# A change to a kernel

A Trainium2 kernel in raw Bass. Each change is traced through the code before it is run; then its result is given, and at the end why.

## The inputs

From the reference program:

~~~python
D_MODEL = 1024
BATCH = 1
SEQ = 1024
DEPTH = 1
MIX_WIDTH = D_MODEL
C_CONV = MIX_WIDTH // 2
CONV_HEADS = 8
C_POOL = MIX_WIDTH - C_CONV
POOL_WINDOWS = (2, 4, 8, 16)
N_POOL_GROUPS = len(POOL_WINDOWS)
POOL_GROUP = C_POOL // N_POOL_GROUPS
CONV_K = 31
D_FF = ((8 * D_MODEL // 3 + 255) // 256) * 256
D_PLE = 256
EPS = 1e-6
kernel_name = "hybrid_conformer_conv_multiscale_pool_block"
_drawn_inputs = setup_inputs
def setup_inputs(seed: int = 0) -> dict:
    key = jax.random.key(seed)
    ks = jax.random.split(key, 20)
    L, D = DEPTH, D_MODEL
    n = lambda k, shape, fan: jax.random.normal(k, shape, jnp.float32) * (fan ** -0.5)
    gain = lambda k, shape: 1.0 + 0.05 * jax.random.normal(k, shape, jnp.float32)
    return {
        "x": jax.random.normal(ks[0], (BATCH, SEQ, D), jnp.float32),
        "p": jax.random.normal(ks[1], (DEPTH, BATCH, SEQ, D_PLE), jnp.float32),
        "g_mix": gain(ks[2], (L, D)),
        "w_in": n(ks[3], (L, D, 2 * C_CONV + C_POOL), D),
        "conv_w": n(ks[4], (L, CONV_K, C_CONV), CONV_K),
        "conv_b": 0.02 * jax.random.normal(ks[5], (L, C_CONV), jnp.float32),
        "ln_g": gain(ks[6], (L, C_CONV)),
        "ln_b": 0.02 * jax.random.normal(ks[7], (L, C_CONV), jnp.float32),
        "pool_w": n(ks[8], (L, N_POOL_GROUPS, POOL_GROUP, POOL_GROUP), POOL_GROUP),
        "pool_scale": gain(ks[9], (L, C_POOL)),
        "w_out": n(ks[10], (L, MIX_WIDTH, D), MIX_WIDTH),
        "g_ffn": gain(ks[11], (L, D)),
        "w_gate_up": n(ks[12], (L, D, 2 * D_FF), D),
        "w_down": n(ks[13], (L, D_FF, D), D_FF),
        "g_ple_gate": gain(ks[14], (L, D)),
        "w_ple_gate": n(ks[15], (L, D, D), D),
        "w_ple_up": n(ks[16], (L, D_PLE, D), D_PLE),
        "g_ple_post": gain(ks[17], (L, D)),
        "g_final": gain(ks[18], (D,)),
    }
def setup_inputs(seed=0):
    import zlib
    import numpy as np
    out = dict(_drawn_inputs(seed))
    spreads = {}
    factors = {'conv_b': 3.937, 'ln_b': 8.0, 'g_ple_gate': 8.0, 'g_ple_post': 3.139}
    for name, (base, spread) in spreads.items():
        noise = np.random.default_rng([zlib.crc32(name.encode()), seed]).standard_normal(out[name].shape)
        drawn = base * np.exp(spread * noise) if base else spread * noise
        out[name] = __import__('jax').numpy.asarray(drawn.astype(out[name].dtype))
    for name, factor in factors.items():
        out[name] = (out[name] * factor).astype(out[name].dtype)
    return out
~~~

## The kernel

This version passes the check below. Parts that the changes do not touch are left out, as marked.

~~~python
import math
from contextlib import ExitStack
import numpy as np
import concourse.bass as bass
from concourse import mybir
F32, F32R, BF16 = mybir.dt.float32, mybir.dt.float32r, mybir.dt.bfloat16
ALU, ACT = mybir.AluOpType, mybir.ActivationFunctionType
P = 128
EPS = 1e-6
BANK = 512
HEADPAD = 16
DMA = 16
def hybrid_block(nc, x, p, g_mix, w_in, conv_w, conv_b, ln_g, ln_b, pool_w, pool_scale, w_out,
                 g_ffn, w_gate_up, w_down, g_ple_gate, w_ple_gate, w_ple_up, g_ple_post,
                 g_final, out):
    SEQ, D = x.shape[1], x.shape[2]
# ... lines 17 to 21 left out
    TT = SEQ // P
    KD = D // P
# ... lines 24 to 26 left out
    HT = TT // HALVES
# ... lines 28 to 32 left out
    assert (SEQ, D, C, KD, KC, KP, GROUPS, HALVES) == (1024, 1024, 512, 8, 4, 2, 4, 2)
    assert F == NCH * 2 * P
    x_v = x[0].rearrange("(t p) d -> t p d", p=P)
    out_v = out[0].rearrange("(t p) d -> t p d", p=P)
# ... lines 37 to 43 left out
    e_dram = nc.dram_tensor("e_scratch", (TT, P, D), F32, kind="Internal").ap()
    x1_dram = nc.dram_tensor("x1_scratch", (TT, P, D), F32, kind="Internal").ap()
    in_dram = nc.dram_tensor("in_scratch", (7, PAIRS, P, BANK), F32, kind="Internal").ap()
    with ExitStack() as ctx:
        place, free_from = {}, [1152]
        assert nc.sbuf_base <= free_from[0]
        def sb(name, shape, dt=F32):
            place[name] = free_from[0]
            free_from[0] += -(-math.prod(shape[1:]) * (2 if dt == BF16 else 4) // 32) * 32
            return nc.alloc_sbuf_tensor_at(name, shape, dt, offset=place[name])
        def over(name, shape, of, skip=0, dt=F32):
            return nc.alloc_sbuf_tensor_at(name, shape, dt, offset=place[of] + skip)
        def sem(name):
            return ctx.enter_context(nc.semaphore(name))
        resid = sb("resid", [P, KC * UW + KC * SEQ])
        xres = resid[:, 0:TT * D].rearrange("p (t d) -> p t d", t=TT)
        u_all = resid[:, 0:KC * UW].rearrange("p (c s) -> p c s", c=KC)
        conv_o = resid[:, KC * UW:KC * UW + KC * SEQ].rearrange("p (c s) -> p c s", c=KC)
        act_hi = sb("act_hi", [P, KD, SEQ], F32R)
        act_lo = sb("act_lo", [P, KD, SEQ], F32R)
        ws_hi = sb("ws_hi", [P, 4, 1024], F32R)
        ws_lo = sb("ws_lo", [P, 4, 1024], F32R)
        bs_hi = sb("bs_hi", [P, 4, 1024], F32R)
        bs_lo = sb("bs_lo", [P, 4, 1024], F32R)
        raw = sb("raw", [P, 4, 1024])
        raw_b = sb("raw_b", [P, 2, 1024])
        wide = sb("wide", [P, 4, SEQ + HEADPAD])
        scr = sb("scr", [P, 3, 1024])
        gain = sb("gain", [P, D])
        junk = sb("junk", [P, 1024], BF16)
        ident = sb("ident", [P, P])
        convw = sb("convw", [P, KC * 32])
        cvec = sb("cvec", [P, 4 * KC])
        qscale = sb("qscale", [P, GROUPS])
        convb, lng, lnb, pscale = (cvec[:, KC * n:KC * (n + 1)] for n in range(4))
# ... lines 79 to 85 stand in the diff
        lrs = sb("lrs", [P, TT])
        ps = ctx.enter_context(nc.psum_tensor("ps", [P, 8, BANK], F32))
        u_bytes = 4 * KC * UW
        gtmp = over("gtmp", [P, 8, BANK], "resid")
        s4 = over("s4", [P, 4, BANK], "resid", u_bytes)
        in_s = over("in_s", [P, 4, BANK], "resid", u_bytes)
        wa_hi = over("wa_hi", [P, 2, BANK], "resid", u_bytes + 8192, F32R)
        wa_lo = over("wa_lo", [P, 2, BANK], "resid", u_bytes + 12288, F32R)
        wc_hi = over("wc_hi", [P, 3, BANK], "scr", 0, F32R)
        wc_lo = over("wc_lo", [P, 3, BANK], "scr", 6144, F32R)
        keep = over("keep", [P, 32, BANK], "act_hi")
        ring_hi = [over(f"ring_hi{e}", [P, 2, BANK], "raw_b" if e == 2 else "wide", 8192 * (e % 2), F32R)
                   for e in range(3)]
        ring_lo = [over(f"ring_lo{e}", [P, 2, BANK], "raw_b" if e == 2 else "wide", 8192 * (e % 2) + 4096, F32R)
                   for e in range(3)]
        def s1(m):
            return (gain[:, 0:BANK] if m == 3 else scr[:, 2, 0:BANK]).rearrange("p (k s) -> p k s", k=4)
        def a21(m):
            return (gain[:, BANK:2 * BANK] if m == 3 else scr[:, 2, BANK:2 * BANK]).rearrange("p (k s) -> p k s", k=4)
        s2, s3 = wide[:, :, 0:BANK], wide[:, :, BANK:2 * BANK]
        def quarter(bank):
            return ps[:, bank, :].rearrange("p (k s) -> p k s", k=4)
# ... lines 108 to 110 left out
        def pair(b):
            return ps[:, b:b + 2, :].rearrange("p a b -> p (a b)")
# ... lines 113 to 122 left out
        out_stored = [sem(f"out_stored{j}") for j in range(2)]
# ... lines 124 to 126 left out
        ss_ok = sem("ss_ok")
        ms_ok = sem("ms_ok")
        rs_ok = sem("rs_ok")
# ... lines 130 to 132 left out
        act_lo_ok = sem("act_lo_ok")
# ... lines 134 to 224 left out
        rows_added = sem("rows_added")
        pg_hi = sem("pg_hi")
        pg_lo = sem("pg_lo")
        pg_mm = sem("pg_mm")
        gate_ok = sem("gate_ok")
        eg_ok = sem("eg_ok")
# ... lines 231 to 236 stand in the diff
        S_B, S_PLE, S_V, S_WOQ, S_WOU = 4, 8, 10, 14, 18
        V_STRIPE, V_GROUP = (2, 0, 3, 1), (3, 2, 1, 0)
        AB = [(0, c) for c in range(KC)] + [(1, c) for c in (2, 3, 0, 1)]
        PG_BANK = (6, 0, 2)
        WO_BANK = (0, 2, 6, 2, 6, 2, 6, 2)
        LN_BANK = ((6, 7, 6, 7), (4, 5, 0, 1))
# ... lines 243 to 251 left out
        def ab_at(c):
            return (ws_hi, ws_lo, 2 * c) if c < 2 else (bs_hi, bs_lo, 2 * (c - 2))
        def q_place(s):
            return wide[:, s, 0:SEQ]
        def sigmoid_b(n):
            return wide[:, 3, HEADPAD + (n % 2) * BANK:HEADPAD + (n % 2 + 1) * BANK]
        def sig_place(n):
# ... lines 259 to 265 stand in the diff
        def x_tile(t, norm):
            return xres[:, (t, t % 4, EVEN_ODD[t])[min(norm, 2)], :]
        HEAD = ((0, 1), (0, 2), (1, 1), (1, 2), (0, 6), (0, 5), (0, 7), (0, 3), (0, 4),
                (1, 6), (1, 5), (1, 7), (1, 3), (1, 4))
        ORDER = HEAD + tuple((q, i) for q in range(2, QUADS) for i in (1, 2, 6, 5, 7, 3, 4))
        def d_done(q, i):
            return ORDER.index((q, i)) + 1
# ... lines 273 to 320 left out
        def xn_place(n):
            return scr[:, (n - 2 * TT) % 3 if n >= 2 * TT else n % 2, :]
        def cols_stripe(w, m):
            return w[:, m, :].rearrange("p (k n) -> p k n", k=KD)
        block = ctx.enter_context(nc.Block())
        @block.sync
        def _(sp):
            def load_gain(g):
                sp.dma_start(gain[:, :], g.partition_broadcast(P)).then_inc(gain_in, DMA)
            def load_cols(view, lo, hi):
                for j, first in enumerate((lo, hi)):
                    sp.dma_start(raw[:, 2 * j:2 * j + 2, :].rearrange("p a (b n) -> p (a b) n", n=256),
                                 view[:, :, bass.ds(first, 256)]).then_inc(raw_in[j], DMA)
            def load_pair(half, signals):
                for j, first in enumerate((0, C)):
                    piece = raw[:, 2 * j:2 * j + 2, :].rearrange("p a (b n) -> p (a b) n", n=256)
                    sp.dma_start(piece[:, :, half * P:(half + 1) * P],
                                 w_in_v[:, :, first + half * P:first + (half + 1) * P]).then_inc(signals[j], DMA)
# ... lines 339 to 348 left out
            sp.dma_start(scr[0:TAPS, 2, 0:C], conv_w[0]).then_inc(const_in, DMA)
            for n, src in enumerate((conv_b, ln_g, ln_b, pool_scale)):
                sp.dma_start(scr[KC * n:KC * (n + 1), 2, C:C + P], src[0].rearrange("(c p) -> c p", p=P))\
# ... lines 352 to 356 left out
            sp.dma_start(raw_b[:, :, :].rearrange("p a (t d) -> p (a t) d", d=DP), p_v).then_inc(rawb_in, DMA)
# ... lines 358 to 362 left out
            sp.dma_start(raw_b[:, :, :], w_pu_v).then_inc(rawb_in, DMA)
# ... lines 364 to 366 left out
            for t in range(TT):
                sp.wait_ge(e_ok, t + 1)
                sp.dma_start(e_dram[t], raw_b[:, t % 2, :]).then_inc(e_stored[t % 2], DMA)
# ... lines 370 to 373 left out
            for t in range(2):
                sp.wait_ge(e_stored[t], DMA * (TT // 2))
                load_x(t, raw_b[:, t, :])
# ... lines 377 to 385 left out
            for t in range(TT):
                sp.wait_ge(rows_added, 2 * (t + 1))
                sp.dma_start(x1_dram[t], xres[:, t % 4, :]).then_inc(x1_stored[t % 4], DMA)
                if t + 2 < TT:
                    load_x(t + 2, raw_b[:, t % 2, :])
            def store_in(form, j, src):
                sp.dma_start(in_dram[form, j], src).then_inc(in_stored[form], DMA)
            def store_pair(j):
                sp.wait_ge(in1_ok, 2 * j + 2)
                store_in(2, j, gate_place(1, 1))
                for n, form in enumerate((3, 5, 4, 6)):
# ... lines 397 to 432 left out
            for n in range(4, STEPS):
# ... lines 434 to 440 left out
                if n in PG_LOAD:
# ... lines 442 to 444 left out
                    sp.dma_start(scr[:, k % 3, :], w_pg_v[:, k, :]).then_inc(pg_in, DMA)
# ... lines 446 to 448 left out
            def load_e(t):
                sp.dma_start(e_place(t), e_dram[EVEN_ODD[t]]).then_inc(e_in[t], DMA)
            sp.wait_ge(ed_mm, 4 * (STEPS - 2))
            load_e(0)
            load_e(1)
            sp.dma_start(raw_b[:, 0, :], g_ple_post[0].partition_broadcast(P)).then_inc(gfin_in, DMA)
            sp.dma_start(raw_b[:, 1, :], g_final.partition_broadcast(P)).then_inc(gfin_in, DMA)
            for t in range(2, TT - 2):
                load_e(t)
# ... lines 458 to 467 stand in the diff
        def _(pool):
            def rms(n, ready, ms_done, done, k_ready, k=None):
                k = k or k_ready
                pool.wait_ge(ready, k_ready)
                pool.tensor_scalar(ss[:, n:n + 1], ss[:, n:n + 1], 1.0 / D, EPS, ALU.mult, ALU.add)\
                    .then_inc(ms_done, 1)
                pool.wait_ge(ms_done, k)
                pool.tensor_tensor(rs[:, n:n + 1], ss[:, n:n + 1], neg_half[:, :], ALU.pow).then_inc(done, 1)
            def lo(dst, src, hi, done):
                pool.tensor_tensor(dst, src, hi.bitcast(F32), ALU.subtract).then_inc(done, 1)
            def split_cols(m, n, hi=ws_hi, lo_=ws_lo, at=None):
                pool.wait_ge(w_hi, n)
                at = m if at is None else at
                lo(cols_stripe(lo_, at), cols_of(raw, m), cols_stripe(hi, at), w_lo)
# ... lines 482 to 485 left out
            pool.memset(neg_half[:, :], -0.5).then_inc(tables_ok, 1)
# ... lines 487 to 490 left out
            def norm_1(t):
                rms(t, ss_ok, ms_ok, rs_ok, t + 1)
# ... lines 493 to 503 left out
            pool.memset(wide[:, :, 0:HEADPAD], 0.0).then_inc(tables_ok, 1)
            pool.wait_ge(tables_ok, N_TABLES)
            def gate_u(n):
# ... lines 507 to 509 left out
                pool.tensor_tensor(u, u, sigmoid_b(n), ALU.mult).then_inc(u_ok, 1)
            def sum_taps(j):
                pool.wait_ge(taps_in, j + 1)
                if j < KC:
                    pool.tensor_tensor(scr[:, 2, :], scr[:, 2, :], wide[:, 0, HEADPAD:], ALU.add).then_inc(taps_more, 1)
                    pool.wait_ge(taps_more, j + 1)
                pool.tensor_tensor(gain[:, :], gain[:, :], scr[:, 2, :], ALU.add).then_inc(taps_sum, 1)
            def p_low(k):
                pool.wait_ge(p_copied, 2 * (k + 1))
                lo(bs_lo[:, k, :], wide[:, 1, HEADPAD:], bs_hi[:, k, :], p_lo_ok)
# ... lines 520 to 534 left out
            for r in range(KP):
                split_row(raw_b, r, bs_hi[:, 2 + r, :], bs_lo[:, 2 + r, :], S_PLE + r + 1)
            gate_u(6)
            for s in range(2):
                split_cols(V_STRIPE[s], S_V + s + 1, at=s)
            sum_taps(KC)
            gate_u(7)
            for s in range(2, 4):
                split_cols(V_STRIPE[s], S_V + s + 1, at=s)
            steps = [0]
            def window(s):
                g = V_GROUP[s]
                src = wide[:, 3 * (s % 2), :]
                pool.wait_ge(v_ev, s + 1)
                for j in range(g + 1):
                    dst, sh = wide[:, 1 + j % 2, :], 1 << j
# ... lines 551 to 553 left out
                    pool.tensor_tensor(dst[:, HEADPAD:], src[:, HEADPAD:],
                                       src[:, HEADPAD - sh:HEADPAD + SEQ - sh], ALU.add).then_inc(win_step, 1)
# ... lines 556 to 559 left out
                first = src[:, HEADPAD:HEADPAD + (2 << g)]
                pool.tensor_tensor(first, first, head[:, g, 0:2 << g], ALU.mult).then_inc(head_ok, 1)
                pool.wait_ge(head_ok, s + 1)
                pool.wait_ge(wv_ok, s + 1)
                pool.tensor_tensor(scr[:, s % 2, :], src[:, HEADPAD:], scr[:, s % 2, :], ALU.subtract)\
                    .then_inc(pooled_ok, 1)
                pool.wait_ge(pooled_ok, s + 1)
            def pooled_low(s):
                pool.wait_ge(pooled_hi, s + 1)
                lo(ws_lo[:, s, :], scr[:, s % 2, :], ws_hi[:, s, :], pooled_lo)
            def q_low(s):
                k = KC + V_GROUP[s]
                pool.wait_ge(q_copied, 2 * (s + 1))
                lo(act_lo[:, k, :], q_place(s), act_hi[:, k, :], q_lo_ok)
            def ln_rs(first, end):
                pool.wait_ge(var_ok, end)
                for t in range(first, end):
                    pool.tensor_tensor(lrs[:, t:t + 1], mv[:, t, 1:2], neg_half[:, :], ALU.pow).then_inc(lrs_ok, 1)
# ... lines 578 to 588 left out
            lo(act_lo[:, 2, BANK:2 * BANK], pw_raw[:, :], act_hi[:, 2, BANK:2 * BANK], pw_lo_ok)
# ... lines 590 to 600 left out
            for j, k in enumerate((2, 3, 0, 1)):
                split_row(raw, k, bs_hi[:, k, :], bs_lo[:, k, :], S_WOU + j + 1)
            def norm_2(t):
                rms(TT + t, ss_ok, ms_ok, rs_ok, TT + t + 1)
            def lo_b(q):
                pool.wait_ge(wb_hi, q + 1)
                hi_, lo_ = (bs_hi[:, 2, :], bs_lo[:, 2, :]) if q % 2 else \
                    (wa_hi[:, :, :].rearrange("p a s -> p (a s)"), wa_lo[:, :, :].rearrange("p a s -> p (a s)"))
                lo(lo_, raw[:, 2 * (q % 2), :], hi_, wb_lo)
            def lo_t12(q):
                pool.wait_ge(t12_hi, q + 1)
                lo(bs_lo[:, 3, :], raw_b[:, 0, :], bs_hi[:, 3, :], t12_lo)
# ... lines 613 to 615 left out
            def lo_t34(q):
# ... lines 617 to 620 left out
                lo(wc_lo[:, 0:2, :].rearrange("p a s -> p (a s)"), raw_b[:, 1, :],
# ... lines 622 to 641 left out
            def e_rms(t):
                rms(4 * TT + t, e_sq, e_ms, e_rs, t + 1)
            def times_post(t):
                pool.wait_ge(e_sq, t + 1)
                if t == 0:
                    pool.wait_ge(gfin_in, 2 * DMA)
                e = e_place(t)
                pool.tensor_tensor(e, e, raw_b[:, 0, :], ALU.mult).then_inc(eg_ok, 1)
            for t in range(TT):
                rms(2 * TT + t, ss_ok, ms_ok, rs_ok, 2 * TT + t + 1)
# ... lines 652 to 667 stand in the diff
                act.activation(dst, src, ACT.Copy, scale=scale).then_inc(done, 1)
            def split_cols(m, raw_count, dst=ws_hi, at=None, signal=None):
                act.wait_ge((signal or raw_in)[m % 2], raw_count)
                copy(cols_stripe(dst, m if at is None else at), cols_of(raw, m), w_hi)
            def split_row(r, dst, raw_count):
                act.wait_ge(raw_in[r // 2], raw_count)
# ... lines 674 to 682 stand in the diff
                for j in range(2):
                    act.wait_ge(turned, 2 * n + j + 1)
                    if n == 2 * TT:
                        act.wait_ge(d_mm, len(ORDER))
                    copy(act_hi[:, 4 * j:4 * j + 4, t * P:(t + 1) * P],
                         ps[:, turn_bank(norm, t) + j, :].rearrange("p (k s) -> p k s", k=4), act_hi_ok)
# ... lines 689 to 691 left out
            def evac_ab(n):
# ... lines 693 to 699 left out
                act.activation(u_all[:, c, PAD + h * BANK:PAD + (h + 1) * BANK], ps[:, b, :], ACT.Copy)
                act.activation(sigmoid_b(n), ps[:, b + 1, :], ACT.Sigmoid)\
                    .then_inc(ab_ev, 1)
            def first_taps(j):
# ... lines 704 to 711 left out
                for k in range(OWN[j]):
                    dst = (gain, scr[:, 2, :], wide[:, 0, HEADPAD:])[k // 2]
                    ins = act.activation(dst[:, (k % 2) * BANK:(k % 2 + 1) * BANK],
                                         u_all[:, c, k + h * BANK:k + (h + 1) * BANK],
                                         ACT.Identity if k == 0 else ACT.Copy, scale=convw[:, c * 32 + k:c * 32 + k + 1],
                                         **({"bias": convb[:, c:c + 1]} if k == 0 else {}))
                ins.then_inc(taps_in, 1)
            def copy_p(k):
# ... lines 720 to 722 left out
                act.activation(wide[:, 1, HEADPAD:], pair(6), ACT.Copy).then_inc(p_copied, 1)
                copy(bs_hi[:, k, :], pair(6), p_copied)
# ... lines 725 to 761 left out
            for r in range(KP):
                copy(bs_hi[:, 2 + r, :], raw_b[:, r, :], w_hi)
            evac_ab(6)
            act.wait_ge(ab_mm, 7)
            for s in range(2):
                split_cols(V_STRIPE[s], 3 * DMA, at=s)
            first_taps(4)
            evac_ab(7)
            for s in range(2, 4):
                split_cols(V_STRIPE[s], 3 * DMA, at=s)
            def evac_v(s):
# ... lines 773 to 777 left out
                copy(wide[:, 3 * (s % 2), HEADPAD:], pair(2 * (s % 2)), v_ev)
            def window_v(s):
# ... lines 780 to 782 left out
                copy(scr[:, s % 2, :], wide[:, 3 * (s % 2), HEADPAD:], wv_ok, scale=float(2 << V_GROUP[s]))
            def pooled_high(s):
                act.wait_ge(pooled_ok, s + 1)
                act.wait_ge(v_mm, s + 1)
                copy(ws_hi[:, s, :], scr[:, s % 2, :], pooled_hi)
            def scale_shift(n):
# ... lines 789 to 792 left out
                act.activation(sig_place(n), ps[:, b, :], ACT.Sigmoid, bias=lnb[:, c:c + 1], scale=lng[:, c:c + 1])
                act.activation(ps[:, b, :], ps[:, b, :], ACT.Identity, bias=lnb[:, c:c + 1],
                               scale=lng[:, c:c + 1]).then_inc(y_ok, 1)
            def mix_high(n):
# ... lines 797 to 800 left out
                copy(act_hi[:, c, h * BANK:(h + 1) * BANK], ps[:, SILU_BANK[n], :], mix_hi_ok)
            def evac_e(t):
# ... lines 803 to 805 left out
                copy(raw_b[:, t % 2, :], pair(2 * (t % 2)), e_ok)
            def evac_q(s):
                g = V_GROUP[s]
                act.wait_ge(q_mm, s + 1)
                act.activation(q_place(s), pair(6), ACT.Copy, scale=qscale[:, g:g + 1]).then_inc(q_copied, 1)
                copy(act_hi[:, KC + g, :], pair(6), q_copied, scale=qscale[:, g:g + 1])
# ... lines 812 to 818 left out
            pooled_high(0)
# ... lines 820 to 822 left out
            pooled_high(1)
# ... lines 824 to 827 left out
            mix_high(1)
            act.wait_ge(pw_in, DMA)
            copy(act_hi[:, 2, BANK:2 * BANK], pw_raw[:, :], pw_hi_ok)
            window_v(3)
            evac_e(0)
            evac_e(1)
            scale_shift(2)
# ... lines 835 to 843 stand in the diff
            wo_q(0)
            evac_e(4)
            evac_q(1)
            wo_q(1)
            evac_e(5)
            evac_q(2)
            wo_q(2)
# ... lines 851 to 862 left out
            def form_hi(t):
                n, m = TT + t, t // 2
                cols = slice(t * P, (t + 1) * P)
                act.wait_ge(turned, 2 * n + 1)
                if t % 2 == 0:
                    copy(act_hi[:, 0:4, cols], quarter(0), fa_hi)
                    act.wait_ge(turned, 2 * n + 2)
                    copy(act_hi[:, 4:8, cols], quarter(1), fa_hi)
                else:
# ... lines 872 to 876 left out
                    copy(act_hi[:, 4:8, cols], quarter(5), fa_hi)
# ... lines 878 to 880 left out
                    copy(act_hi[:, 0:4, cols], s1(m), fs1_hi)
# ... lines 882 to 891 left out
            def hi_t12(q):
# ... lines 893 to 897 left out
                copy(bs_hi[:, 3, :], raw_b[:, 0, :], t12_hi)
            def hi_t34(q):
# ... lines 900 to 904 left out
                copy(wc_hi[:, 0:2, :].rearrange("p a s -> p (a s)"), raw_b[:, 1, :], t34_hi)
# ... lines 906 to 911 left out
            def hi_s2(lo_, hi_):
                act.wait_ge(fs2_ok, hi_)
                act.wait_ge(rows_done, 2 * TT)
                cols = slice(lo_ * P, hi_ * P)
                copy(s_form(ws_hi, bs_hi, 6)[:, :, cols], s2[:, :, cols], fs2_hi)
            def copy_p1(q):
# ... lines 918 to 922 left out
                act.activation(gtmp[:, q % 2, :], ps[:, X_BANK[q % 2], :], ACT.Copy).then_inc(p1_ok, 1)
            def copy_u2(q):
# ... lines 925 to 929 left out
                act.activation(gtmp[:, 2, :], ps[:, X_BANK[q % 2], :], ACT.Copy).then_inc(u2_ok, 1)
            def copy_p5(q):
# ... lines 932 to 934 left out
                act.activation(gtmp[:, 3, :], ps[:, Z_BANK[q % 2], :], ACT.Copy).then_inc(p5_ok, 1)
            def sigmoid_0(q):
# ... lines 937 to 942 left out
                act.activation(gate_place(q, 0), gtmp[:, q % 2, :], ACT.Sigmoid).then_inc(sig0_ok, 1)
            def sigmoid_1(q):
# ... lines 945 to 949 left out
                act.activation(gate_place(q, 1), ps[:, X_BANK[q % 2], :], ACT.Sigmoid).then_inc(sig1_ok, 1)
# ... lines 951 to 964 left out
            def pg_row(k):
                act.wait_ge(pg_in, DMA * (k + 1))
                hi_ = ws_hi if k < 4 else bs_hi
                copy(hi_[:, k % 4, :], scr[:, k % 3, :], pg_hi)
# ... lines 969 to 1026 left out
            for t in range(4, TT):
                act.wait_ge(ed_ok, 25 + t - 4)
                square(t, 2)
                if t == 5:
                    turned_hi(2, 2)
            turned_hi(3, 2)
            def gate(t, j, c):
# ... lines 1034 to 1040 stand in the diff
                    act.wait_ge(e_sq, t)
                else:
                    act.wait_ge(ss_ok, 3 * TT)
                act.activation(junk[:, :], e_place(t), ACT.Square,
                               accum_out=ss[:, 4 * TT + t:4 * TT + t + 1]).then_inc(e_sq, 1)
            square_e(0)
            square_e(1)
            turned_hi(4, 2)
            gate(0, 0, slice(0, D))
            turned_hi(5, 2)
            gate(1, 0, slice(0, D))
            turned_hi(6, 2)
            turned_hi(7, 2)
            for t in range(TT):
                for j, c in enumerate(pieces(t)):
                    if t >= 2:
                        gate(t, j, c)
                if t == 0:
                    act.wait_ge(e_sq, 2)
                for j, c in enumerate(pieces(t)):
                    act.wait_ge(res_ok, t + j + 1)
                    square(t, 3, c, j)
                if t + 2 < TT:
# ... lines 1064 to 1069 stand in the diff
                pe.matmul(dst, w_lo_, m_hi, start=start, stop=False, skip_group_check=onto)
                pe.matmul(dst, w_hi_, m_lo, start=False, stop=False, skip_group_check=onto)
                return pe.matmul(dst, w_hi_, m_hi, start=False, stop=stop, skip_group_check=onto)
            def cols_mm(bank, m, h, kk=range(KD), stripes=None):
                hi_, lo_ = stripes or (ws_hi, ws_lo)
                for k in kk:
                    w = slice(k * P, (k + 1) * P)
                    mv_ = slice(h * BANK, (h + 1) * BANK)
                    last = product(ps[:, bank, :], hi_[:, m, w], lo_[:, m, w],
                                   act_hi[:, k, mv_], act_lo[:, k, mv_], k == 0, k == KD - 1)
                return last
            def rows_mm(bank0, t, ks, stripes, first, final, rows=None):
                lasts = []
                for d in range(2):
                    for j, k in enumerate(ks):
                        hi_, lo_, r = stripes(k)
                        c = slice(d * BANK, (d + 1) * BANK)
                        r_hi, r_lo = rows or (act_hi, act_lo)
                        last = product(ps[:, bank0 + d, :], r_hi[:, k, t * P:(t + 1) * P],
                                       r_lo[:, k, t * P:(t + 1) * P], hi_[:, r, c], lo_[:, r, c],
                                       first and j == 0, final and j == len(ks) - 1)
                    lasts.append(last)
                return lasts
            def turn(t, norm):
                n = norm * TT + t
                pe.wait_ge(xn_ok, n + 1)
                for j in range(2):
                    if norm == 0 and t >= 4:
                        pe.wait_ge(act_lo_ok, 2 * n + j - 3)
# ... lines 1099 to 1103 left out
                    if norm == 2:
                        if t in (0, 4):
                            pe.wait_ge(ed_ok, 24 if t == 0 else 28)
                        else:
                            pe.wait_ge(act_lo_ok, 2 * (TT + t) + j - 1)
                    for q in range(4):
                        k = 4 * j + q
                        ins = pe.transpose(ps[:, turn_bank(norm, t) + j, q * P:(q + 1) * P],
                                           xn_place(n)[:, k * P:(k + 1) * P], ident[:, :])
                    ins.then_inc(turned, 1)
# ... lines 1114 to 1116 left out
            def ab_part(n, j, kk=range(KD)):
                h, c = AB[n]
                hi_, lo_, m = ab_at(c)
                return cols_mm(2 * (n % 2) + j, m + j, h, kk, (hi_, lo_))
            pe.wait_ge(w_lo, 1)
            pe.wait_ge(act_lo_ok, 2 * HT)
# ... lines 1123 to 1126 left out
            for c in range(KC):
                pe.transpose(ps[:, 2, c * 32:c * 32 + TAPS], scr[0:TAPS, 2, c * P:(c + 1) * P],
                             ident[0:TAPS, 0:TAPS])
            pe.transpose(ps[:, 3, 0:4 * KC], scr[0:4 * KC, 2, C:C + P], ident[0:4 * KC, 0:4 * KC])\
# ... lines 1131 to 1133 left out
            for n in range(1, 2 * KC):
# ... lines 1135 to 1141 left out
                if n == KC:
                    pe.wait_ge(act_lo_ok, 2 * TT)
# ... lines 1144 to 1148 left out
                if n in (4, 5):
# ... lines 1150 to 1154 left out
                    for h in range(HALVES):
                        for q in range(HT):
                            ins = pe.transpose(ps[:, 6 + h, q * P:(q + 1) * P],
                                               raw_b[:, :, :].rearrange("p a (t d) -> p (a t) d", d=DP)
                                               [:, h * HT + q, k * P:(k + 1) * P], ident[:, :])
                    ins.then_inc(p_turned, 1)
            def conv_turn(t):
                if t == 2:
                    pe.wait_ge(n_ok, 2)
                for c in range(KC):
                    ins = pe.transpose(ps[:, LN_BANK[t // HT][t % HT], c * P:(c + 1) * P],
                                       conv_o[:, c, t * P:(t + 1) * P], ident[:, :])
                ins.then_inc(lnf_mm, 1)
            def normed_turn(h, c):
# ... lines 1169 to 1171 left out
                for q in range(HT):
                    t = h * HT + q
                    ins = pe.transpose(ps[:, b, q * P:(q + 1) * P], conv_o[:, c, t * P:(t + 1) * P], ident[:, :])
                ins.then_inc(lnb_mm, 1)
# ... lines 1176 to 1195 left out
            def q_group(s):
# ... lines 1197 to 1203 left out
                w = slice(BANK + g * P, BANK + (g + 1) * P)
                for h in range(HALVES):
                    mv_ = slice(h * BANK, (h + 1) * BANK)
                    last = product(ps[:, 6 + h, :], act_hi[:, 2, w], act_lo[:, 2, w],
                                   ws_hi[:, s, mv_], ws_lo[:, s, mv_], True, True)
                last.then_inc(q_mm, 1)
# ... lines 1210 to 1223 left out
            def wo_stripe(k):
                return (ws_hi, ws_lo, KD - 1 - k) if k >= 4 else (bs_hi, bs_lo, k)
            def rows_out(t, ks, first, final):
                done = rows_mm(WO_BANK[t], t, ks, wo_stripe, first, final)
                if final:
                    for ins in done:
                        ins.then_inc(rows_done, 1)
                return done[-1]
            def pair_step(k, first, final):
                for t in range(2):
                    rows_out(t, (k,), first, final)
# ... lines 1235 to 1240 left out
            for j, k in enumerate((2, 3, 0, 1)):
# ... lines 1242 to 1244 left out
            rows_out(2, range(KD), True, True)
# ... lines 1246 to 1252 left out
            rows_out(3, range(KD), True, True)
# ... lines 1254 to 1257 left out
            rows_out(4, range(4, KD), True, False)
            pe.wait_ge(rows_added, 8)
            rows_out(5, range(4, KD), True, False)
# ... lines 1261 to 1268 left out
            rows_out(6, range(KD), True, True)
# ... lines 1270 to 1272 left out
            def last_half(d):
                c = slice(d * BANK, (d + 1) * BANK)
                for k in range(KD):
                    hi_, lo_, r = wo_stripe(k)
                    last = product(ps[:, WO_BANK[7] + d, :], act_hi[:, k, 7 * P:8 * P], act_lo[:, k, 7 * P:8 * P],
                                   hi_[:, r, c], lo_[:, r, c], k == 0, k == KD - 1)
                last.then_inc(rows_done, 1)
# ... lines 1280 to 1284 left out
            def quad_part(q, i):
# ... lines 1286 to 1315 left out
                for k in range(4):
                    w = slice(k * P, (k + 1) * P)
                    if i in (6, 7, 3):
                        dst = ps[:, bank, :]
                        m_hi, m_lo = s_form(ws_hi, bs_hi, i)[:, k, :], s_form(ws_lo, bs_lo, i)[:, k, :]
                    else:
                        dst = ps[:, bank, :].rearrange("p (m s) -> p m s", s=P)
                        at = (k + (4 if i in (2, 4) else 0), 1 if i in (5, 4) else 0)
                        m_hi, m_lo = token_half(act_hi, *at), token_half(act_lo, *at)
                    last = product(dst, w_hi_[:, w], w_lo_[:, w], m_hi, m_lo, i in (1, 2, 5) and k == 0, k == 3, i in (6, 7, 4, 3))
                last.then_inc(d_mm, 1)
# ... lines 1327 to 1331 left out
            def step_mm(n, m):
                pi, i, j = e_step(n)
                rows, cols = slice(m * P, (m + 1) * P), slice(0, BANK)
                hi_, lo_ = ring_hi[n % 3], ring_lo[n % 3]
                return product(ps[:, E_BANKS[E_SET[pi]][m], :], hi_[:, 0, rows], lo_[:, 0, rows],
                               hi_[:, 1, cols], lo_[:, 1, cols], j == 0 and i in (1, 5, 2), j == PAIRS - 1, i in (6, 7, 4, 3))
# ... lines 1338 to 1352 left out
            for m in range(4):
                for n in range(STEPS - 3, STEPS):
                    last = step_mm(n, m)
                last.then_inc(ed_mm, 1)
            def pg_stripe(k):
                return (ws_hi, ws_lo, k) if k < 4 else (bs_hi, bs_lo, k - 4)
            def gate_rows(t, ks):
                if ks[0] == 0:
# ... lines 1361 to 1368 stand in the diff
            gate_rows(0, range(4, 8))
            turn(3, 2)
            pe.wait_ge(ed_ok, 28)
            for t in range(1, 3):
                gate_rows(t, range(4))
# ... lines 1374 to 1382 stand in the diff
                dve.tensor_tensor(dst, src, hi.bitcast(F32), ALU.subtract).then_inc(done, 1)
            def turned_lo(t, norm):
                n = t if norm == 0 else TT + t
                for j in range(2):
                    dve.wait_ge(act_hi_ok, 2 * n + j + 1)
                    at = (slice(None), slice(4 * j, 4 * j + 4), slice(t * P, (t + 1) * P))
                    lo(act_lo[at], ps[:, turn_bank(norm, t) + j, :].rearrange("p (k s) -> p k s", k=4),
                       act_hi[at], act_lo_ok)
            def normed(t, norm, gains):
# ... lines 1392 to 1394 left out
                dve.wait_ge(rs_ok, n + 1)
                if n >= 2:
                    dve.wait_ge(turned, 2 * n - (4 if n >= 2 * TT + 3 else 2))
                if n == 2 * TT:
                    dve.wait_ge(pg_lo, KD)
                dve.scalar_tensor_tensor(out=xn_place(n), in0=x_tile(t, norm), scalar=rs[:, n:n + 1],
                                         in1=gain[:, :], op0=ALU.mult, op1=ALU.mult).then_inc(xn_ok, 1)
# ... lines 1402 to 1420 left out
            dve.tensor_copy(convw[:, :].rearrange("p (c k) -> p c k", c=KC)[:, :, 0:TAPS],
                            ps[:, 2, 0:KC * 32].rearrange("p (c k) -> p c k", c=KC)[:, :, 0:TAPS])\
                .then_inc(const_ok, 1)
            dve.tensor_copy(cvec[:, :], ps[:, 3, 0:4 * KC]).then_inc(const_ok, 1)
            dve.wait_ge(const_ok, 2)
            for g in range(GROUPS):
                ins = dve.tensor_scalar(qscale[:, g:g + 1], pscale[:, g:g + 1], 1.0 / (2 << g), None, ALU.mult)
            ins.then_inc(const_ok, 1)
# ... lines 1429 to 1433 left out
            dve.wait_ge(act_lo_ok, 2 * TT)
            even, odd = ps[:, 4, :], ps[:, 5, :]
            last_odd = TAPS - 1 if TAPS % 2 == 0 else TAPS - 2
            def convolve(j, between):
# ... lines 1438 to 1445 left out
                for n, k in enumerate(range(OWN[j], TAPS)):
# ... lines 1447 to 1449 left out
                    dve.scalar_tensor_tensor(out=conv_c if k == last_odd else acc,
# ... lines 1451 to 1453 left out
                                             op0=ALU.mult, op1=ALU.add).then_inc(taps_done, 1)
# ... lines 1455 to 1457 left out
                dve.tensor_tensor(conv_c, even, conv_c, ALU.add).then_inc(taps_done, 1)
            def ln_stats(tiles):
                for t in tiles:
                    dve.wait_ge(lnf_mm, t + 1)
                    dve.bn_stats(bst[:, t, :], ps[:, LN_BANK[t // HT][t % HT], :]).then_inc(bn_ok, 1)
# ... lines 1463 to 1465 left out
                for t in tiles:
                    dve.wait_ge(mv_ok, t + 1)
                    dve.tensor_scalar(mv[:, t, 1:2], mv[:, t, 1:2], EPS, None, ALU.add).then_inc(var_ok, 1)
            def ln_scale(tiles):
                for t in tiles:
                    dve.wait_ge(lrs_ok, t + 1)
                    dve.tensor_scalar(conv_o[:, :, t * P:(t + 1) * P],
                                      ps[:, LN_BANK[t // HT][t % HT], :].rearrange("p (c s) -> p c s", c=KC),
                                      mv[:, t, 0:1], lrs[:, t:t + 1], ALU.subtract, ALU.mult).then_inc(n_ok, 1)
            def silu(n):
                y = ps[:, SILU_BANK[n], :]
                dve.wait_ge(y_ok, n + 1)
                dve.tensor_tensor(y, y, sig_place(n), ALU.mult).then_inc(silu_ok, 1)
            def mix_low(n):
                h, c = divmod(n, KC)
                at = (slice(None), c, slice(h * BANK, (h + 1) * BANK))
                dve.wait_ge(mix_hi_ok, n + 1)
                lo(act_lo[at], ps[:, SILU_BANK[n], :], act_hi[at], mix_lo_ok)
            def add_x(t):
                dve.wait_ge(x_in[t], 2 * DMA)
                if t >= 4:
                    dve.wait_ge(x1_stored[t % 4], DMA)
                    dve.wait_ge(ss_ok, TT + t - 3)
                for d in range(2):
                    dve.wait_ge(rows_done, 2 * t + d + 1)
                    c = slice(d * BANK, (d + 1) * BANK)
                    dve.tensor_tensor(xres[:, t % 4, c], ps[:, WO_BANK[t] + d, :], raw_b[:, t % 2, c], ALU.add)\
# ... lines 1493 to 1525 left out
            def even_lo(m):
                cols = slice(2 * m * P, (2 * m + 1) * P)
                for j in range(2):
                    dve.wait_ge(fa_hi, 3 * m + j + 1)
                    lo(act_lo[:, 4 * j:4 * j + 4, cols], quarter(j), act_hi[:, 4 * j:4 * j + 4, cols], fa_lo)
            def pair_forms(m):
                cols, odd = slice(m * P, (m + 1) * P), slice((2 * m + 1) * P, (2 * m + 2) * P)
# ... lines 1533 to 1539 left out
                dve.tensor_tensor(s1(m), quarter(5), a21(m), ALU.add).then_inc(fs1_ok, 1)
# ... lines 1541 to 1549 left out
            def s2_lo(first, end):
                dve.wait_ge(fs2_hi, 1 if first == 0 else 2)
                cols = slice(first * P, end * P)
                lo(s_form(ws_lo, bs_lo, 6)[:, :, cols], s2[:, :, cols], s_form(ws_hi, bs_hi, 6)[:, :, cols], fs2_lo)
            def t_12(q):
# ... lines 1555 to 1560 left out
                dve.tensor_tensor(raw_b[:, 0, 0:BANK], b_block(q, 1, 1), raw_b[:, 0, BANK:2 * BANK], ALU.subtract)\
                   .then_inc(t12_ok, 1)
            def t_34(q):
                if q:
                    dve.wait_ge(t34_lo, q)
                dve.tensor_tensor(raw_b[:, 1, 0:BANK], b_block(q, 1, 1), b_block(q, 0, 1), ALU.subtract)\
                   .then_inc(t34_ok, 1)
                dve.wait_ge(t12_ok, 2 * q + 2)
                dve.tensor_tensor(raw_b[:, 1, BANK:2 * BANK], b_block(q, 1, 0), raw_b[:, 0, 0:BANK], ALU.subtract)\
                   .then_inc(t34_ok, 1)
            def c11(q):
                dve.wait_ge(p1_ok, q + 1)
                dve.wait_ge(d_mm, d_done(q, 2))
                dve.tensor_tensor(gtmp[:, q % 2, :], ps[:, Z_BANK[q % 2], :], gtmp[:, q % 2, :], ALU.add)\
                   .then_inc(c11_ok, 1)
            def gs_0(q):
                dve.wait_ge(sig0_ok, q + 1)
                dve.tensor_tensor(gate_place(q, 0), gtmp[:, q % 2, :], gate_place(q, 0), ALU.mult).then_inc(gs0_ok, 1)
            def c22(q):
                dve.wait_ge(p5_ok, q + 1)
                dve.wait_ge(d_mm, d_done(q, 7))
                dve.tensor_tensor(gtmp[:, 3, :], ps[:, X_BANK[q % 2], :], gtmp[:, 3, :], ALU.add).then_inc(c22_ok, 1)
            def in_0(q):
                dve.wait_ge(u2_ok, q + 1)
                dve.wait_ge(d_mm, d_done(q, 3))
                dve.tensor_tensor(gtmp[:, 2, :], ps[:, Z_BANK[q % 2], :], gtmp[:, 2, :], ALU.add).then_inc(c12_ok, 1)
                dve.wait_ge(c12_ok, q + 1)
                dve.wait_ge(gs0_ok, q + 1)
                dve.tensor_tensor(gate_place(q, 0), gate_place(q, 0), gtmp[:, 2, :], ALU.mult).then_inc(in0_ok, 1)
            def in_1(q):
                dve.wait_ge(sig1_ok, q + 1)
                dve.tensor_tensor(gate_place(q, 1), ps[:, X_BANK[q % 2], :], gate_place(q, 1), ALU.mult)\
# ... lines 1593 to 1595 left out
                dve.tensor_tensor(gate_place(q, 1), gate_place(q, 1), gtmp[:, 3, :], ALU.mult).then_inc(in1_ok, 1)
            def in_forms(j):
# ... lines 1598 to 1605 left out
                dve.tensor_tensor(in_s[:, 0, :], a21_, a22, ALU.add).then_inc(in_s_ok, 1)
# ... lines 1607 to 1635 left out
            for n, i in enumerate((7, 3)):
# ... lines 1637 to 1660 left out
            def pg_low(k):
                dve.wait_ge(pg_hi, k + 1)
                hi_, lo_ = (ws_hi, ws_lo) if k < 4 else (bs_hi, bs_lo)
                lo(lo_[:, k % 4, :], scr[:, k % 3, :], hi_[:, k % 4, :], pg_lo)
# ... lines 1665 to 1670 left out
            def step_sum(pi, m):
# ... lines 1672 to 1678 left out
                dve.tensor_tensor(x_, x_, ps[:, E_BANKS[E_SET[pi]][m], :], ALU.add).then_inc(ed_ok, 1)
# ... lines 1680 to 1709 left out
            def gated(t, j, c):
                g = wide[:, t % 2, c]
                dve.wait_ge(gate_ok, t + j + 1)
                dve.wait_ge(eg_ok, t + 1)
                dve.wait_ge(e_rs, t + 1)
                dve.scalar_tensor_tensor(out=g, in0=g, scalar=rs[:, 4 * TT + t:4 * TT + t + 1],
                                         in1=e_place(t)[:, c], op0=ALU.mult, op1=ALU.mult)\
                    .then_inc(ge_ok, 1)
                dve.wait_ge(ge_ok, t + j + 1)
                x_ = x_tile(t, 3)[:, c]
                dve.tensor_tensor(x_, x_, g, ALU.add).then_inc(res_ok, 1)
            def final(t):
# ... lines 1722 to 1731 stand in the diff
                for j, c in enumerate(pieces(t)):
# ... lines 1733 to 1739 stand in the diff
    import concourse.bacc as bacc
    from concourse.bass_utils import run_bass_kernel_spmd
    nc = bacc.Bacc("TRN2", target_bir_lowering=False, num_devices=1, dynamic_dma_scratch_size=1024)
    arrays, args = {}, {}
    for name in INPUTS:
        a = np.ascontiguousarray(inputs[name])
# ... lines 1746 to 1750 left out
~~~

## The check

Each version is built for the chip and then run in the instruction-level simulator with its race detector on. The run must end, and the outputs must be finite and agree with the reference within bounds. A version can fail by a data race, a semaphore race, a deadlock, NaN or inf, wrong values, a read of memory that it has not written, or a refusal by the build. The simulator fills memory that was never written with NaN and refuses most reads of bytes that still belong to an earlier tile. The race detector takes semaphore waits and drains, with what follows from them, as order. Queue order serves between TensorE's matmuls and transposes, except in the row-tile case below; on another engine it does not order a compute instruction's write after an earlier compute instruction's read, whatever the distance. It also counts as data races, when nothing orders them, two engines on one PSUM bank and 32-partition quadrant, reads included; two matmuls from different row tiles of one tiling mode into one bank and quadrant; and two Pool instructions in which different Q7 cores both read or both write the same 16 partitions, the cores being counted from each operand's start partition. A wait on an engine's compute instruction covers its earlier compute instructions. Most reads of SBUF or PSUM bytes last written under another tensor's name are refused, padding included.

## Change 1, to the kernel above

~~~diff
--- before.py
+++ after.py
@@ -79,7 +79,7 @@
         head = sb("head", [P, GROUPS, HEADPAD])
         pw_raw = sb("pw_raw", [P, GROUPS * P])
         neg_half = sb("neg_half", [P, 1])
-        ss = sb("ss", [P, 5 * TT + 1])
+        ss = sb("ss", [P, 5 * TT + 2])
         rs = sb("rs", [P, 5 * TT])
         bst = sb("bst", [P, TT, 6])
         mv = sb("mv", [P, TT, 2])
@@ -231,6 +231,8 @@
         ge_ok = sem("ge_ok")
         res_ok = sem("res_ok")
         fin_ok = sem("fin_ok")
+        fin_act_ok = sem("fin_act_ok")
+        xg_ok = sem("xg_ok")
         N_IN, N_PLE, N_WO = 12, KP, KD
         N_TABLES = 2 + sum(2 << g for g in range(GROUPS))
         GU0 = N_IN + N_PLE + N_WO
@@ -259,7 +261,12 @@
             h, c = divmod(n, KC)
             return wide[:, c, 0:BANK] if h else u_all[:, c, 0:BANK]
         def pieces(t):
-            return (slice(0, D),) if t < TT - 1 else (slice(0, BANK), slice(BANK, D))
+            return (slice(0, D),) if t < TT - 1 else (slice(0, BANK), slice(BANK, 3 * BANK // 2), slice(3 * BANK // 2, D))
+        def gate_bank(t, j):
+            b = PG_BANK[t % 3]
+            if t < TT - 1:
+                return pair(b)
+            return ps[:, (b, b + 1, 4)[j], 0:BANK if j == 0 else BANK // 2]
         def e_place(t):
             return raw[:, t - 2, :] if 2 <= t < TT - 2 else wide[:, 2 + t % 2, 0:D]
         EVEN_ODD = (0, 2, 4, 6, 1, 3, 5, 7)
@@ -458,10 +465,13 @@
             for t in range(2):
                 sp.wait_ge(ge_ok, t + 1)
                 load_e(TT - 2 + t)
-            for t in range(TT):
-                for j, c in enumerate(pieces(t)):
-                    sp.wait_ge(fin_ok, t + j + 1)
-                    sp.dma_start(out_v[EVEN_ODD[t]][:, c], scr[:, t % 2, c]).then_inc(out_stored[t % 2], DMA)
+            for t in range(TT - 1):
+                sp.wait_ge(fin_ok, t + 1)
+                sp.dma_start(out_v[EVEN_ODD[t]], scr[:, t % 2, :]).then_inc(out_stored[t % 2], DMA)
+            for j, ready in enumerate((fin_ok, fin_act_ok)):
+                c = slice(j * BANK, (j + 1) * BANK)
+                sp.wait_ge(ready, TT if j == 0 else 1)
+                sp.dma_start(out_v[EVEN_ODD[TT - 1]][:, c], scr[:, (TT - 1) % 2, c]).then_inc(out_stored[1], DMA)
             sp.wait_ge(out_stored[0], DMA * (TT // 2))
             sp.wait_ge(out_stored[1], DMA * (TT // 2 + 1))
         @block.gpsimd
@@ -652,16 +662,21 @@
             for t in range(2):
                 e_rms(t)
                 times_post(t)
-            for t in range(TT):
-                if t == TT - 1:
-                    pool.wait_ge(ss_ok, 3 * TT + t + 2)
-                    n = 3 * TT + t
-                    pool.tensor_tensor(ss[:, n:n + 1], ss[:, n:n + 1], ss[:, 5 * TT:5 * TT + 1], ALU.add)\
-                        .then_inc(ss_ok, 1)
-                rms(3 * TT + t, ss_ok, ms_ok, rs_ok, 3 * TT + t + (3 if t == TT - 1 else 1), 3 * TT + t + 1)
+            for t in range(TT - 1):
+                rms(3 * TT + t, ss_ok, ms_ok, rs_ok, 3 * TT + t + 1)
                 if t + 2 < TT:
                     e_rms(t + 2)
                     times_post(t + 2)
+            n, first, last = 4 * TT - 1, 5 * TT, 5 * TT + 1
+            pool.wait_ge(ss_ok, 4 * TT + 1)
+            pool.tensor_tensor(ss[:, n:n + 1], ss[:, n:n + 1], ss[:, first:first + 1], ALU.add).then_inc(ss_ok, 1)
+            pool.wait_ge(ss_ok, 4 * TT + 2)
+            pool.tensor_scalar(ss[:, n:n + 1], ss[:, n:n + 1], 1.0 / D, EPS, ALU.mult, ALU.add).then_inc(ss_ok, 1)
+            pool.wait_ge(ss_ok, 4 * TT + 4)
+            pool.tensor_scalar(ss[:, n:n + 1], ss[:, last:last + 1], 1.0 / D, ss[:, n:n + 1], ALU.mult, ALU.add)\
+                .then_inc(ms_ok, 1)
+            pool.wait_ge(ms_ok, 4 * TT)
+            pool.tensor_tensor(rs[:, n:n + 1], ss[:, n:n + 1], neg_half[:, :], ALU.pow).then_inc(rs_ok, 1)
         @block.scalar
         def _(act):
             def copy(dst, src, done, scale=1.0):
@@ -674,9 +689,9 @@
                 copy(dst, raw[:, r, :], w_hi)
             def square(t, norm, c=slice(0, 1024), more=0):
                 n = norm * TT + t
-                at = 5 * TT if more else n
+                at = 5 * TT + more - 1 if more else n
                 if n:
-                    act.wait_ge(ss_ok, n + more)
+                    act.wait_ge(ss_ok, n + more + (2 if more == 2 else 0))
                 act.activation(junk[:, c], x_tile(t, norm)[:, c], ACT.Square, accum_out=ss[:, at:at + 1]).then_inc(ss_ok, 1)
             def turned_hi(t, norm):
                 n = norm * TT + t
@@ -835,9 +850,9 @@
             scale_shift(3)
             first_taps(7)
             evac_e(2)
-            pooled_high(2)
             mix_high(2)
             mix_high(3)
+            pooled_high(2)
             evac_e(3)
             pooled_high(3)
             evac_q(0)
@@ -1034,7 +1049,7 @@
                 act.wait_ge(pg_mm, t + j + 1)
                 if t >= 2:
                     act.wait_ge(res_ok, t - 1)
-                act.activation(wide[:, t % 2, c], pair(PG_BANK[t % 3])[:, c], ACT.Sigmoid).then_inc(gate_ok, 1)
+                act.activation(wide[:, t % 2, c], gate_bank(t, j), ACT.Sigmoid).then_inc(gate_ok, 1)
             def square_e(t):
                 act.wait_ge(e_in[t], DMA)
                 if t:
@@ -1064,6 +1079,10 @@
                     act.wait_ge(ss_ok, 3 * TT + t + 1)
                     square_e(t + 2)
                     act.wait_ge(e_sq, t + 3)
+            act.wait_ge(rs_ok, 4 * TT)
+            act.wait_ge(xg_ok, 3)
+            act.activation(scr[:, (TT - 1) % 2, BANK:D], scr[:, (TT - 1) % 2, BANK:D], ACT.Copy,
+                           scale=rs[:, 4 * TT - 1:4 * TT]).then_inc(fin_act_ok, 1)
         @block.tensor
         def _(pe):
             def product(dst, w_hi_, w_lo_, m_hi, m_lo, start, stop, onto=False):
@@ -1361,8 +1380,7 @@
                     pe.wait_ge(act_lo_ok, 2 * (TT + t + 1))
                 done = rows_mm(PG_BANK[t % 3], t, ks, pg_stripe, ks[0] == 0, ks[-1] == KD - 1)
                 if ks[-1] == KD - 1:
-                    for ins in done[-len(pieces(t)):]:
-                        ins.then_inc(pg_mm, 1)
+                    done[-1].then_inc(pg_mm, 1)
             pe.wait_ge(pg_lo, KD)
             gate_rows(0, range(4))
             turn(2, 2)
@@ -1374,9 +1392,18 @@
                 turn(2 * t + 2, 2)
                 gate_rows(t, range(4, 8))
                 turn(2 * t + 3, 2)
-            for t in range(3, TT):
+            for t in range(3, TT - 1):
                 pe.wait_ge(gate_ok, t - 2)
                 gate_rows(t, range(8))
+            t = TT - 1
+            pe.wait_ge(act_lo_ok, 2 * (TT + t + 1))
+            pe.wait_ge(gate_ok, t - 2)
+            for j, c in enumerate(pieces(t)):
+                for k in range(KD):
+                    hi_, lo_, r = pg_stripe(k)
+                    last = product(gate_bank(t, j), act_hi[:, k, t * P:(t + 1) * P], act_lo[:, k, t * P:(t + 1) * P],
+                                   hi_[:, r, c], lo_[:, r, c], k == 0, k == KD - 1)
+                last.then_inc(pg_mm, 1)
         @block.vector
         def _(dve):
             def lo(dst, src, hi, done):
@@ -1722,10 +1749,12 @@
                 dve.wait_ge(rs_ok, 3 * TT + t + 1)
                 if t >= 2:
                     dve.wait_ge(out_stored[t % 2], DMA * (t // 2))
-                for c in pieces(t):
-                    dve.scalar_tensor_tensor(out=scr[:, t % 2, c], in0=x_tile(t, 3)[:, c],
-                                             scalar=rs[:, 3 * TT + t:3 * TT + t + 1], in1=raw_b[:, 1, c],
-                                             op0=ALU.mult, op1=ALU.mult).then_inc(fin_ok, 1)
+                dve.scalar_tensor_tensor(out=scr[:, t % 2, :], in0=x_tile(t, 3), scalar=rs[:, 3 * TT + t:3 * TT + t + 1],
+                                         in1=raw_b[:, 1, :], op0=ALU.mult, op1=ALU.mult).then_inc(fin_ok, 1)
+            def final_weight(j, c):
+                t = TT - 1
+                dve.wait_ge(res_ok, t + j + 1)
+                dve.tensor_tensor(scr[:, t % 2, c], x_tile(t, 3)[:, c], raw_b[:, 1, c], ALU.mult).then_inc(xg_ok, 1)
             dve.wait_ge(gfin_in, 2 * DMA)
             dve.wait_ge(turned, 2 * 3 * TT)
             for t in range(TT):
@@ -1733,7 +1762,14 @@
                     gated(t, j, c)
                     if t and j == 0:
                         final(t - 1)
-            final(TT - 1)
+                    if t == TT - 1:
+                        if j == 0:
+                            dve.wait_ge(out_stored[1], DMA * (TT // 2 - 1))
+                        final_weight(j, c)
+            dve.wait_ge(rs_ok, 4 * TT)
+            dve.wait_ge(xg_ok, 1)
+            c = slice(0, BANK)
+            dve.tensor_scalar(scr[:, 1, c], scr[:, 1, c], rs[:, 4 * TT - 1:4 * TT], None, ALU.mult).then_inc(fin_ok, 1)
 INPUTS = ["x", "p", "g_mix", "w_in", "conv_w", "conv_b", "ln_g", "ln_b", "pool_w", "pool_scale", "w_out",
           "g_ffn", "w_gate_up", "w_down", "g_ple_gate", "w_ple_gate", "w_ple_up", "g_ple_post", "g_final"]
 def kernel(**inputs):
~~~

### Trace

1. Hunks in order.
- `ss` grows from 41 to 42 columns.
- Semaphores `fin_act_ok` and `xg_ok` are new.
- `pieces(7)` becomes three slices, 0:512, 512:768 and 768:1024. `gate_bank(7, j)` gives banks 0, 1 and 4.
- SP stores tiles 0 to 6 whole, and tile 7 in two halves gated by `fin_ok` and `fin_act_ok`.
- Pool's last `rms` becomes a chain over ss columns 31, 40 and 41, counting on `ss_ok`, `ms_ok` and `rs_ok`.
- `square` has a new column and a new wait for `more`.
- `pooled_high(2)` moves behind `mix_high(2)` and `mix_high(3)`.
- `gate` reads `gate_bank`.
- ACT gains a closing scaled copy on scr slot 1.
- PE gets one `pg_mm` per tile 0 to 6, and three products for tile 7.
- DVE's `final` is whole-tile, `final_weight` is new, and the closing `tensor_scalar` is new.

2. Space. 41 columns are 164 bytes and 42 are 168, and both pad to 192 under the rounding in `sb`. Every later offset stays put. Two semaphores are added; the total sits partly in omitted lines.

3. `ss_ok` for tile 7, with n = 31. Squares 0 to 30 leave 31. Piece 0 waits 31, writes column 31 and makes 32. Piece 1 has more=1: it writes column 40, waits 32 and makes 33. Pool waits `4 * TT + 1` = 33, adds column 40 and makes 34. It waits 34, applies 1/D and EPS, and makes 35. Piece 2 has more=2: it writes column 41, waits 31+2+2 = 35 and makes 36. Pool waits `4 * TT + 4` = 36. Can a different increment meet one of these waits? No: each increment by one engine is behind a wait on the previous value, so the series 33, 34, 35, 36 has one order.

4. Pool arithmetic. Column 31 is s0+s1, then (s0+s1)/D + EPS, then `ss[:, last]`/D plus that. This equals the total mean square plus EPS. The last `tensor_scalar` takes an immediate and a [P,1] pointer, and its output is column 31, which is also the pointer. A one-column instruction reads it before writing it. All operands are in SBUF, so GpSimd's lack of PSUM access does not matter. Column 41 is written by the accumulator before the read, by the wait of 36. `ms_ok`: 24 plus 7 from tiles 0 to 6, plus 1, gives 32 = `4 * TT`. `rs_ok` likewise reaches 32.

5. Junk. Pieces write disjoint columns of `junk`, and the waits on `ss_ok` order them behind `square(6)`. `square_e` is closed by `act.wait_ge(e_sq, t + 3)`.

6. PE and gates. `pg_mm` is 1 per tile to 7, then 8, 9, 10; `gate(7, j)` waits t+j+1 = 8, 9, 10. For t=3, PE waits `gate_ok` 1, and for t=7 it waits 5, which is gate(4), the last reader of banks 0 and 1 since 4%3 = 1. While PE fills bank 1, ACT reads bank 0. While PE fills bank 4, ACT reads bank 1. No two engines share a bank here.

7. Could bank 4 still be in use from norm 2's transposes or from the down-projection sums? `turn_bank` and `E_BANKS` are omitted. PE first waits `act_lo_ok` at 2*(8+7+1) = 32. The last `turned_lo` makes 32 on DVE, after `act_hi_ok` 32 on ACT. Those waits cover every earlier DVE or ACT read, and the step sums come before the last of the transposes' residues. The gates that ACT runs afterwards read only banks 0 to 3 and 6 and 7. The suspicion closes.

8. The operands of the new products. The weight slice is `act_hi[:, k, 896:1024]`, the moving slice `hi_[:, r, c]` is 512, 256 and 256 wide, and the destinations match in width. Each fits one bank. Start is at k=0 and stop at k=7, one group per bank. `pg_lo` was waited for earlier on PE.

9. The gate destination. `gate(7, j)` writes `wide[:, 1, c]`, last read by gated(5). `act.wait_ge(res_ok, t - 1)` is 6, which tile 5 makes. `gated(7, j)` waits `gate_ok` 8+j and `ge_ok` 8+j, and makes `res_ok` 8, 9, 10. `eg_ok` and `e_rs` reach 8 in Pool's t=5 pass, before its new tail.

10. DVE on scr slot 1. For t=1, `final(0)` comes after gated(1). For t=4, `final(3)` waits `out_stored[1]` at 16, the store of tile 1. For t=7, after gated(7, 0), `final(6)` writes slot 0 after `out_stored[0]` 48 and `rs_ok` 31; the latter needs only square(6). Then `dve.wait_ge(out_stored[1], 48)` covers the stores of tiles 1, 3 and 5, so `final_weight(0)` overwrites slot 1 safely. SP issued tile 5's store on `fin_ok` 6, so there is no cycle. Tile 7's stores are issued later and cannot supply any of those 48.

11. `final_weight(j)` waits `res_ok` 8+j, so the in-place x addition has landed. Its `raw_b[:, 1, c]` is the final gain, behind `gfin_in`. `xg_ok` goes 1, 2, 3.

12. The closing halves. ACT waits `rs_ok` 32 and `xg_ok` 3, then scales columns 512:1024 in place; a [P,1] scale on Copy is a legal ACTIVATE operand. DVE waits `rs_ok` 32 and `xg_ok` 1 and scales columns 0:512. The ranges are disjoint. The product x·gain·rs is the same value reassociated. `fin_ok` is 7 after tile 6 and 8 here, matching SP's `TT`; the other half waits `fin_act_ok` 1.

13. SP's end. `out_stored[0]` gets four stores, 64. `out_stored[1]` gets tiles 1, 3, 5 and two halves, 80 = `DMA * (TT // 2 + 1)`. Two stores in flight share it, but the Trainium skill's DMA warning is about partial counts; the wait is for the complete total.

14. Cycle check over tile 7: ACT's third square needs Pool's 35, which needs square 1, which needs `res_ok` 9. DVE supplies 8, 9 and 10 without needing `rs_ok` 32, since its wait for that follows the loop. No cycle.

15. The moved `pooled_high(2)`. It reads `scr[:, 0, :]` and writes `ws_hi[:, 2, :]`; mix_high(2) and mix_high(3) read SILU banks and write `act_hi[:, 2, 0:512]` and `act_hi[:, 3, 0:512]`. `pw_raw`'s split lies at `act_hi[:, 2, 512:1024]`, so there is no overlap. Could it form a cycle? mix_high(3) needs silu(3) on DVE, which needs `y_ok` 4 from scale_shift(3), issued earlier on ACT. A cycle needs DVE to sit, before silu(3), behind something Pool issues after `pool.wait_ge(pooled_hi, 3)`. The DVE and Pool orders there are omitted, so this stays unproved.

16. Does any consumer take pooled slot 2 as done from a mix signal? `pooled_low(2)` waits `pooled_hi` 3 directly. `q_group`'s waits are omitted. `pooled_hi` still counts 0, 1, 2, 3 in order.

17. Weighing. The whole tail closes by counts. The riskiest new access is PE's write of bank 4, closed by `pe.wait_ge(act_lo_ok, 2 * (TT + t + 1))`. The remaining doubt is a deadlock through the moved `pooled_high(2)`, possible only through unprinted ordering. The forecast is a pass.

Verdict before the run: it passes the check (chance of passing: 84 in 100).

### Result

The version passed the check. It also gave the right result on a Trainium2 chip.

## Why change 1 passed

A near version failed with a data race:

~~~text
PsumBankConflict: PSUM bank conflict (core 0): Activation READ(ps) and the earlier PE WRITE(ps) both use PSUM bank 1, partitions 0-31, and nothing orders them: the earlier instruction is PE instruction #4533 and engine Activation is only synchronized with PE instructions through #4513.
Prior Instruction I-7998 :  PE Matmult out=[dt.float32@ps_set+768:[[4096, 128], [1, 256]]] in=[dt.float32r@bs_lo_55_set+2816:[[4096, 128], [1, 256]], dt.float32r@act_hi_50_set+7040:[[8192, 128], [1, 128]]] start_tensor_calc=False stop_tensor_calc=False tile_size=(128, 128) tile_position=(0, 0) 
[cut]
~~~

From that version to this one:

~~~diff
--- before.py
+++ after.py
@@ -263,4 +263,9 @@
         def pieces(t):
             return (slice(0, D),) if t < TT - 1 else (slice(0, BANK), slice(BANK, 3 * BANK // 2), slice(3 * BANK // 2, D))
+        def gate_bank(t, j):
+            b = PG_BANK[t % 3]
+            if t < TT - 1:
+                return pair(b)
+            return ps[:, (b, b + 1, 4)[j], 0:BANK if j == 0 else BANK // 2]
         def e_place(t):
             return raw[:, t - 2, :] if 2 <= t < TT - 2 else wide[:, 2 + t % 2, 0:D]
@@ -1045,5 +1050,5 @@
                 if t >= 2:
                     act.wait_ge(res_ok, t - 1)
-                act.activation(wide[:, t % 2, c], pair(PG_BANK[t % 3])[:, c], ACT.Sigmoid).then_inc(gate_ok, 1)
+                act.activation(wide[:, t % 2, c], gate_bank(t, j), ACT.Sigmoid).then_inc(gate_ok, 1)
             def square_e(t):
                 act.wait_ge(e_in[t], DMA)
@@ -1394,8 +1399,8 @@
             pe.wait_ge(act_lo_ok, 2 * (TT + t + 1))
             pe.wait_ge(gate_ok, t - 2)
-            for c in pieces(t):
+            for j, c in enumerate(pieces(t)):
                 for k in range(KD):
                     hi_, lo_, r = pg_stripe(k)
-                    last = product(pair(PG_BANK[t % 3])[:, c], act_hi[:, k, t * P:(t + 1) * P], act_lo[:, k, t * P:(t + 1) * P],
+                    last = product(gate_bank(t, j), act_hi[:, k, t * P:(t + 1) * P], act_lo[:, k, t * P:(t + 1) * P],
                                    hi_[:, r, c], lo_[:, r, c], k == 0, k == KD - 1)
                 last.then_inc(pg_mm, 1)
~~~

The easiest place to break is tile 7's gate, now three products. PE goes straight from one piece to the next while ACT reads the finished one, ordered only by `pg_mm` 8, 9, 10. The PSUM skill page and the stated check agree on the rule: two engines may not touch one bank and quadrant unordered, even at disjoint columns.

`return ps[:, (b, b + 1, 4)[j], 0:BANK if j == 0 else BANK // 2]` keeps it right. With b = 0 the pieces use banks 0, 1 and 4, so PE never fills the bank that ACT may be reading.

The near version used `pair(PG_BANK[t % 3])[:, c]`, which put columns 512:768 and 768:1024 both in bank 1. Its message shows PE writing at offset 768, 256 wide. The operands at `bs_lo` 2816 and `act_hi` 7040 are r = 2 and k = 6 of the third piece. #4533 is 20 instructions after #4513: six products of three, plus the second matmul of the seventh. So #4513 ends the second piece, and the reader is likely `gate(7, 1)`, which waits `pg_mm` 9.

Reuse of banks 0 and 1 rests on `pe.wait_ge(gate_ok, t - 2)`, value 5, after `gate(4)`.

The trace in hindsight. The forecast was right. Step 6 decided it: "While PE fills bank 4, ACT reads bank 1."
Step 7 is false in "read only banks 0 to 3 and 6 and 7": `gate(7, 2)` reads bank 4, after `pg_mm` 10.
Step 10 is false in "needs only square(6)": Pool issues `rms(30)` behind `e_rms(7)` and `times_post(7)`, so `rs_ok` 31 also needs `e_sq` 8. ACT waits for that value before `square(6)`, so no cycle follows.
Step 7's earlier use of bank 4 rested on the omitted `turn_bank` and `E_BANKS`, and on step sums whose calls are not printed. Step 15 left the order around the moved `pooled_high(2)` open. The passing run settles both for the checker: no conflict on bank 4, no deadlock. The chip's right result was observed separately.

To carry over. When a PSUM result is split into more pieces so that one engine reads a piece while PE computes the next, check that each piece lies in a different bank from every earlier piece whose read PE has not waited for, not merely in different columns, and that the added bank's earlier accesses are ordered before.
